# A change to a kernel

A Trainium2 kernel in Tile. Each change is traced through the code before it is run; then its result is given, and at the end why.

## The inputs

From the reference program:

~~~python
D_MODEL = 1024
BATCH = 1
SEQ = 1024
DEPTH = 1
DEC_BATCH = 8
DEC_SEQ = 8
PAST_LEN = 8192
PAGE_SIZE = 128
EPS = 1e-6
POOL_WINDOWS = (2, 4, 8, 16)
N_POOL_GROUPS = len(POOL_WINDOWS)
D_POOL = D_MODEL // 2
POOL_GROUP = D_POOL // N_POOL_GROUPS
POOL_BUF = max(POOL_WINDOWS) - 1
SSM_EXPAND = 2
D_INNER = SSM_EXPAND * D_MODEL
HEAD_DIM = 64
N_HEADS = D_INNER // HEAD_DIM
N_BC_GROUPS = 4
HEADS_PER_GROUP = N_HEADS // N_BC_GROUPS
D_STATE = 128
CONV_W = 4
D_XBC = D_INNER + 2 * N_BC_GROUPS * D_STATE
CHUNK = 128
N_BRANCH = 2
SPLITS = (D_POOL, 2 * D_POOL, 2 * D_POOL + D_INNER, 2 * D_POOL + D_INNER + D_XBC,
          2 * D_POOL + D_INNER + D_XBC + N_HEADS)
IN_COLS = 2 * D_POOL + D_INNER + D_XBC + N_HEADS + N_BRANCH * D_MODEL
kernel_name = "pool_ssd_gated_hybrid_step"
_drawn_inputs = setup_inputs
def setup_inputs(seed: int = 0) -> dict:
    key = jax.random.key(seed)
    ks = jax.random.split(key, 24)
    nrm = lambda k, shape, s: jax.random.normal(k, shape, jnp.float32) * s
    dt0 = jnp.exp(jax.random.uniform(ks[13], (DEPTH, N_HEADS), jnp.float32, np.log(1e-3), np.log(1e-1)))
    return {
        "x_prompt": nrm(ks[0], (BATCH, SEQ, D_MODEL), 1.0),
        "x_sample": nrm(ks[1], (DEC_BATCH, DEC_SEQ, D_MODEL), 1.0),
        "state_pool": nrm(ks[2], (DEPTH, DEC_BATCH, POOL_BUF, D_POOL), 1.0),
        "state_conv": nrm(ks[3], (DEPTH, DEC_BATCH, CONV_W - 1, D_XBC), 1.0),
        "state_ssm": nrm(ks[4], (DEPTH, DEC_BATCH, N_HEADS, HEAD_DIM, D_STATE), 0.5),
        "c_prompt": nrm(ks[5], (BATCH, D_MODEL), 1.0),
        "c_sample": nrm(ks[6], (DEC_BATCH, D_MODEL), 1.0),
        "w_ada": nrm(ks[7], (DEPTH, D_MODEL, 3 * D_MODEL), 0.5 * D_MODEL ** -0.5),
        "b_ada": nrm(ks[8], (DEPTH, 3 * D_MODEL), 0.02),
        "norm_g": 1.0 + nrm(ks[9], (DEPTH, D_MODEL), 0.05),
        "w_in": nrm(ks[10], (DEPTH, D_MODEL, IN_COLS), D_MODEL ** -0.5),
        "conv_w": nrm(ks[11], (DEPTH, CONV_W, D_XBC), CONV_W ** -0.5),
        "conv_b": nrm(ks[12], (DEPTH, D_XBC), 0.02),
        "dt_bias": dt0 + jnp.log(-jnp.expm1(-dt0)),
        "a_log": jnp.log(jax.random.uniform(ks[14], (DEPTH, N_HEADS), jnp.float32, 1.0, 16.0)),
        "d_skip": 1.0 + nrm(ks[15], (DEPTH, N_HEADS), 0.1),
        "ssm_norm_g": 1.0 + nrm(ks[16], (DEPTH, D_INNER), 0.05),
        "pool_w": nrm(ks[17], (DEPTH, N_POOL_GROUPS, POOL_GROUP, POOL_GROUP), POOL_GROUP ** -0.5),
        "pool_scale": 1.0 + nrm(ks[18], (DEPTH, D_POOL), 0.1),
        "w_pool_out": nrm(ks[19], (DEPTH, D_POOL, D_MODEL), D_POOL ** -0.5),
        "w_ssm_out": nrm(ks[20], (DEPTH, D_INNER, D_MODEL), D_INNER ** -0.5),
        "w_o": nrm(ks[21], (DEPTH, D_MODEL, D_MODEL), D_MODEL ** -0.5),
        "final_g": 1.0 + nrm(ks[22], (D_MODEL,), 0.05),
    }
def setup_inputs(seed=0):
    import zlib
    import numpy as np
    out = dict(_drawn_inputs(seed))
    spreads = {}
    factors = {'d_skip': 8.0, 'ssm_norm_g': 7.011, 'pool_scale': 5.987}
    for name, (base, spread) in spreads.items():
        noise = np.random.default_rng([zlib.crc32(name.encode()), seed]).standard_normal(out[name].shape)
        drawn = base * np.exp(spread * noise) if base else spread * noise
        out[name] = __import__('jax').numpy.asarray(drawn.astype(out[name].dtype))
    for name, factor in factors.items():
        out[name] = (out[name] * factor).astype(out[name].dtype)
    return out
~~~

## The kernel

This version passes the check below. Parts that the changes do not touch are left out, as marked.

~~~python
from contextlib import ExitStack
import concourse.bass as bass
import concourse.tile as tile
from concourse import mybir
from concourse.masks import make_identity
from concourse._compat import with_exitstack
F32 = mybir.dt.float32
F32R = mybir.dt.float32r
AF = mybir.ActivationFunctionType
# ... lines 10 to 15 stand in the diff
SEQ = 1024
NB = 8
NS = 64
T = SEQ + NS
DI = 2048
NH = 32
NG = 4
DP = 512
DX = 3072
CH = 128
NC = SEQ // CH
EPS = 1e-6
C_UP, C_ZP, C_Z, C_X, C_DT, C_G = 0, 512, 1024, 3072, 6144, 6176
BLK = ((0, 364), (364, 362), (726, 362))
WINS = (2, 4, 8, 16)
@with_exitstack
def tile_pool_ssd_step(
    ctx: ExitStack, tc: tile.TileContext,
    x_prompt, x_sample, state_pool, state_conv, state_ssm, c_prompt, c_sample,
    w_ada, b_ada, norm_g, w_in, conv_w, conv_b, dt_bias, a_log, d_skip, ssm_norm_g,
    pool_w, pool_scale, w_pool_out, w_ssm_out, w_o, final_g,
    y_prompt, y_sample, new_pool_p, new_conv_p, new_ssm_p, new_pool_s, new_conv_s, new_ssm_s,
):
    nc = tc.nc
    uid = [0]
    def nm(s):
        uid[0] += 1
# ... lines 43 to 49 stand in the diff
    psA = ctx.enter_context(tc.tile_pool(name="psA", bufs=3, space=PSUM))
    psB = ctx.enter_context(tc.tile_pool(name="psB", bufs=5, space=PSUM))
    sp_cm = tc.tile_pool(name="sp", bufs=2)
    sp = sp_cm.__enter__()
    def G(shape, dt=F32):
# ... lines 55 to 60 stand in the diff
        return psA.tile([P, 512], F32, tag="mm", name=nm("mm"))
    def const(shape, name, dt=F32):
# ... lines 63 to 69 stand in the diff
    ident = const([P, P], "ident")
    make_identity(nc, ident)
    mask = sp.tile([P, P], F32, tag="mask", name="mask", bufs=1)
    nc.gpsimd.memset(mask, 1.0)
    nc.gpsimd.affine_select(mask, mask, [[1, P]], ALU.is_ge, 0.0, base=0, channel_multiplier=-1)
    maskS = sp.tile([NS, NB, 8], F32, tag="maskS", name="maskS", bufs=1)
# ... lines 76 to 85 stand in the diff
    nc.gpsimd.memset(eps, EPS)
    rc = const([P, 15], "rc")
    for t in range(15):
        nc.gpsimd.memset(rc[:, t:t + 1], 1.0 / (t + 1))
# ... lines 90 to 126 stand in the diff
    V.tensor_copy(vT, ps[:, :44])
# ... lines 128 to 167 stand in the diff
        V.tensor_tensor(lo, t, hi.bitcast(F32), ALU.subtract)
        hh_.append(hi)
# ... lines 170 to 176 stand in the diff
            lo = wp.tile([P, 4, P], F32R, tag="wlo", name=nm("wlo"))
            act(hi[:, :, :ncols], raw[:, :, :ncols], AF.Copy)
            nc.gpsimd.tensor_tensor(lo[:, :, :ncols], raw[:, :, :ncols], hi[:, :, :ncols].bitcast(F32), ALU.subtract)
            out.append((hi, lo))
        return out
    def gemm(w, rh, rl, nk, done, ncols=P):
        for bi, (o, n) in enumerate(BLK):
            ps = PA()
            for k in range(nk):
                hi, lo = w[k // 4]
                a, b = hi[:, k % 4, :ncols], lo[:, k % 4, :ncols]
# ... lines 188 to 285 stand in the diff
            act(o15[:, 1], ps[:NS, P:2 * P], AF.Copy)
            store_(new_pool_p[0, 0, :, gi * P:(gi + 1) * P], o15[:15, 0])
            store_(new_pool_s[0, :, 7:15, gi * P:(gi + 1) * P], o15[:, 1])
            a = up
            av = us
            for l in range(L):
                st = 1 << l
                o0 = 2 * st - 1
                b = G([P, 15 + SEQ])
                bv = sm.tile([P, NB, 23], F32, tag="bv", name=nm("bv"), bufs=2)
                V.tensor_tensor(b[:, o0:], a[:, o0:15 + SEQ], a[:, o0 - st:15 + SEQ - st], ALU.add)
                V.tensor_tensor(bv[:, :, o0:], av[:, :, o0:], av[:, :, o0 - st:23 - st], ALU.add)
                a, av = b, bv
# ... lines 299 to 302 left out
            V.tensor_tensor(e[:, :wn - 1], a[:, 15:15 + wn - 1], rc[:, :wn - 1], ALU.mult)
            V.tensor_tensor(d[:, :wn - 1], e[:, :wn - 1], up[:, 15:15 + wn - 1], ALU.subtract)
            V.scalar_tensor_tensor(d[:, SEQ:].rearrange("p (b t) -> p b t", t=8), av[:, :, 15:], 1.0 / wn,
                                   us[:, :, 15:], ALU.mult, ALU.subtract)
            y = G([P, T])
            for o, n in BLK:
                ps = PB()
                mm(ps[:, :n], pwt[:, gi, :], d[:, o:o + n], start=True, stop=True)
                act(y[:, o:o + n], ps[:, :n], AF.Copy, scale=pscl[:, gi:gi + 1])
            yp_[gi] = y
        return run
    def zp_unit(gi):
        def run(w):
# ... lines 316 to 322 stand in the diff
            act(hi, y, AF.Copy)
# ... lines 324 to 347 stand in the diff
            sg = G([P, T])
            def done(o, n, ps):
                act(sg[:, o:o + n], ps[:, :n], AF.Sigmoid)
            proj(w, done)
            store_(gs_d[m], sg)
        return run
    gate_d = dr.tile([NB + 1, D], F32, tag="gate_d", name="gate_d")
    def gate_unit():
        pg = [PB(), PB()]
        for k in range(KT):
            wg = G([P, D])
            load(wg, w_ada[0, k * P:(k + 1) * P, 2 * D:3 * D])
            for half in range(2):
                mm(pg[half][:9, :], scT[:, k, :], wg[:, half * 512:half * 512 + 512], start=(k == 0), stop=(k == KT - 1))
        bg = G([NB + 1, D])
        load(bg, b_ada[0, 2 * D:3 * D].partition_broadcast(NB + 1))
        for half in range(2):
            s = slice(half * 512, half * 512 + 512)
            V.tensor_tensor(bg[:, s], bg[:, s], pg[half][:9, :], ALU.add)
# ... lines 367 to 373 stand in the diff
            load(stc, state_conv[0, :, :, mc * P:(mc + 1) * P].rearrange("b t c -> (b t) c"))
            ps = PB()
            nc.tensor.transpose(ps[:, :24], stc, ident[:24, :24])
            act(rsm[:, :, 0:3], ps[:, :24].rearrange("p (b t) -> p b t", t=3), AF.Copy)
            def done(o, n, ps):
                e = min(o + n, SEQ) - o
                act(rp[:, 3 + o:3 + o + e], ps[:, :e], AF.Copy)
                if e < n:
                    act(rsm[:, :, 3:11], ps[:, e:n].rearrange("p (b t) -> p b t", t=8), AF.Copy)
            proj(w, done)
            t27 = sm.tile([P, 27], F32, tag="t27", name=nm("t27"), bufs=2)
            nc.gpsimd.tensor_copy(t27[:, 0:3], rp[:, SEQ:SEQ + 3])
            nc.gpsimd.tensor_copy(t27[:, 3:27].rearrange("p (b t) -> p b t", t=3), rsm[:, :, 8:11])
            ps = PB()
            nc.tensor.transpose(ps[:27, :P], t27, ident)
            o27 = sm.tile([27, P], F32, tag="o27", name=nm("o27"), bufs=2)
            act(o27, ps[:27, :P], AF.Copy)
            store_(new_conv_p[0, 0, :, mc * P:(mc + 1) * P], o27[0:3])
            store_(new_conv_s[0, :, :, mc * P:(mc + 1) * P], o27[3:27])
            d = G([P, T])
            dv = d[:, SEQ:].rearrange("p (b t) -> p b t", t=8)
            V.tensor_scalar(d[:, :SEQ], rp[:, 0:SEQ], cvT[:, mc:mc + 1], cvT[:, 96 + mc:97 + mc], ALU.mult, ALU.add)
            V.tensor_scalar(dv, rsm[:, :, 0:8], cvT[:, mc:mc + 1], cvT[:, 96 + mc:97 + mc], ALU.mult, ALU.add)
            for k in range(1, 4):
                cw = cvT[:, 24 * k + mc:24 * k + mc + 1]
                V.scalar_tensor_tensor(d[:, :SEQ], rp[:, k:k + SEQ], cw, d[:, :SEQ], ALU.mult, ALU.add)
                V.scalar_tensor_tensor(dv, rsm[:, :, k:k + 8], cw, dv, ALU.mult, ALU.add)
            act(d, d, AF.Silu)
            store(d)
        return run
    xt_ = [None] * 16
# ... lines 405 to 410 left out
    def ssd_chunk(g, c):
# ... lines 412 to 414 left out
        dec = sp.tile([P, 8, P], F32, tag="dec", name=nm("dec"))
        load(dec[:S, :, :S], acs_d[8 * g:8 * g + 8, o:o + S].partition_broadcast(S))
        if c > 0:
            E2 = sp.tile([P, 4, P], F32, tag="E2", name=nm("E2"))
# ... lines 419 to 421 left out
        px = PB()
# ... lines 423 to 425 left out
        xd = sp.tile([P, 8, 64], F32, tag="xd", name=nm("xd"))
        xw = sp.tile([P, 8, 64], F32, tag="xw", name=nm("xw"), bufs=1)
        V.tensor_tensor(xd[:S], pxv, dtT[:S, c, 8 * g:8 * g + 8].unsqueeze(2).to_broadcast([S, 8, 64]), ALU.mult)
        V.tensor_tensor(xw[:S], pxv, wdT[:S, c, 8 * g:8 * g + 8].unsqueeze(2).to_broadcast([S, 8, 64]), ALU.mult)
        pb = PB()
# ... lines 431 to 436 left out
        V.tensor_tensor(cb[:S, :S], pc[:S, :S],
                        mask[:S, :S] if c < NC else maskS.rearrange("p b i -> p (b i)"), ALU.mult)
        for h in range(8):
            V.tensor_scalar(dec[:S, h, :S], dec[:S, h, :S], acT[:S, c, 8 * g + h:8 * g + h + 1], 0.0,
                            ALU.subtract, ALU.min)
        act(dec[:S, :, :S], dec[:S, :, :S], AF.Exp)
        V.tensor_tensor(dec[:S, :, :S], dec[:S, :, :S], cb[:S, :S].unsqueeze(1).to_broadcast([S, 8, S]), ALU.mult)
        pi = PB()
        for h in range(8):
            q, hh = divmod(h, 2)
            mm(pi[64 * hh:64 * hh + 64, q * S:(q + 1) * S], xd[:S, h, :], dec[:S, h, :S], start=True, stop=True)
        if c == NC:
            pn = PB()
            Bb = sp.tile([P, 8, P], F32, tag="dec", name=nm("Bb"))[:NS]
# ... lines 451 to 456 stand in the diff
                for q in range(4):
                    nc.tensor.transpose(pt[:, q * P:(q + 1) * P], h0[:, q, :], ident)
                hT = sp.tile([P, 512], F32, tag="hT", name=nm("hT"), bufs=1)
                act(hT, pt, AF.Copy)
                for q in range(4):
                    mm(pn[:, q * S + 8 * b:q * S + 8 * b + 8], hT[:, q * P:(q + 1) * P],
                       Cf[:, o + 8 * b:o + 8 * b + 8], start=True, stop=True)
                pu = PB()
                for q in range(4):
                    mm(pu[:, q * P:(q + 1) * P], xw[:S, 2 * q:2 * q + 2, :], Bb[:, b, :], start=True, stop=True)
                for q in range(4):
                    V.scalar_tensor_tensor(h0[:, q, :], h0[:, q, :], E2[:, q, 8 * b + 7:8 * b + 8],
                                           pu[:, q * P:(q + 1) * P], ALU.mult, ALU.add)
# ... lines 470 to 474 left out
        if c > 0:
            t = sp.tile([P, 4, P], F32, tag="yt", name=nm("yt"), bufs=1)
            V.tensor_tensor(t[:, :, :S], pn[:, :4 * S].rearrange("p (q i) -> p q i", i=S), E2[:, :, :S], ALU.mult)
            V.tensor_tensor(t[:, :, :S], pi[:, :4 * S].rearrange("p (q i) -> p q i", i=S), t[:, :, :S], ALU.add)
            ysrc = [t[:, q, :S] for q in range(4)]
        else:
            ysrc = [pi[:, q * S:(q + 1) * S] for q in range(4)]
        for q in range(4):
            xm = xt_[4 * g + q][:, o:o + S]
            V.scalar_tensor_tensor(xm, xm, Dv[:, 4 * g + q:4 * g + q + 1], ysrc[q], ALU.mult, ALU.add)
        if c < NC:
            pu = PB()
            mm(pu, bt, xw.rearrange("p h d -> p (h d)"), start=True, stop=True)
            hn = sp.tile([P, 512], F32, tag="hst", name=nm("hst"))
            if c == 0:
# ... lines 490 to 496 stand in the diff
                pt = PB()
                for q in range(4):
                    nc.tensor.transpose(pt[:, q * P:(q + 1) * P], hn[:, q * P:(q + 1) * P], ident)
                fo = sp.tile([P, 4, P], F32, tag="h0", name=nm("fo"), bufs=2)
                act(fo, pt.rearrange("p (q n) -> p q n", n=P), AF.Copy)
                store_(new_ssm_p[0, 0, 8 * g:8 * g + 8].rearrange("(q h) p n -> (h p) q n", h=2), fo)
    SPILL = (0, 1)
    mpool = []
    def M(shape=(P, T), dt=F32):
        return mpool[0].tile(list(shape), dt, tag="m", name=nm("m"))
    y_d = {m: dr.tile([P, T], F32, tag=f"y{m}", name=f"y{m}") for g in SPILL for m in range(4 * g, 4 * g + 4)}
    def spill(g):
        if g in SPILL:
            for m in range(4 * g, 4 * g + 4):
# ... lines 511 to 537 stand in the diff
        return (wcols(C_Z + m * P), z_unit(m))
    def group(g):
        o = []
        for q in range(4):
            mc = 4 * g + q
            o.append((wcols(C_X + mc * P), conv_unit(mc, put(xt_, mc))))
        o.append((wcols(C_X + (16 + g) * P), conv_unit(16 + g, put(Bt_, g))))
        o.append((wcols(C_X + (20 + g) * P), conv_unit(20 + g, put(Ct_, g))))
        return o
# ... lines 547 to 553 stand in the diff
        out, j = [], 0
        for i, u in enumerate(main):
            out.append(u)
            e = (i + 1) * len(side) // len(main)
            out += side[j:e]
            j = e
# ... lines 560 to 580 stand in the diff
    nxt = 0
    done_w = 0
    for i, (pf, run) in enumerate(units):
        if pf is not None:
            while nxt < len(widx) and nxt <= done_w + AHEAD:
                pend[widx[nxt]] = units[widx[nxt]][0]()
                nxt += 1
            done_w += 1
            run(pend.pop(i))
        else:
            run(None)
    rstd = sq_acc
    for o, n in BLK:
        ps = PB()
# ... lines 595 to 623 stand in the diff
        ms.append(mt)
    wo = []
    for k in range(8):
        hi, lo = H([P, D]), (G([P, D], F32R) if k < 6 else M((P, D), F32R))
        for half in range(2):
            c = slice(half * 512, half * 512 + 512)
            raw = wp.tile([P, 512], F32, tag="raw", name=nm("raw"))
            load(raw, w_o[0, k * P:(k + 1) * P, c])
            act(hi[:, c], raw, AF.Copy)
            V.tensor_tensor(lo[:, c], raw, hi[:, c].bitcast(F32), ALU.subtract)
# ... lines 634 to 640 stand in the diff
        ml.append(lo)
    fg = M((P, D))
    load(fg, final_g.partition_broadcast(P))
    gp_ = M((P, D))
    load(gp_, gate_d[0:1, :].squeeze(0).partition_broadcast(P))
    gsm = M((P, D))
    for b in range(NB):
        load(gsm[8 * b:8 * b + 8, :], gate_d[b + 1:b + 2, :].squeeze(0).partition_broadcast(8))
    sso = const([P, 9], "sso")
    for i in range(9):
        n = P if i < 8 else NS
        xt = M((P, D))
        load(xt[:n], x_prompt[0, i * P:(i + 1) * P, :] if i < 8 else x_sample.rearrange("b t d -> (b t) d"))
        gt = gp_ if i < 8 else gsm
        r = M((P, D))
        for half in range(2):
# ... lines 657 to 676 left out
def kernel(**inputs):
    import numpy as _np
    import concourse.bacc as _bacc
    from concourse.bass_utils import run_bass_kernel_spmd as _run
    nc = _bacc.Bacc("TRN2", target_bir_lowering=False, num_devices=1)
    arrays, args = {}, []
    for name in _INS:
        a = _np.ascontiguousarray(inputs[name])
        arrays[f"in_{name}"] = a
        args.append(nc.dram_tensor(f"in_{name}", a.shape, mybir.dt.from_np(a.dtype), kind="ExternalInput").ap())
# ... lines 687 to 693 stand in the diff
~~~

## The check

Each version is built for the chip and then run in the instruction-level simulator with its race detector on. The run must end, and the outputs must be finite and agree with the reference within bounds. A version can fail by a data race, a semaphore race, a deadlock, NaN or inf, wrong values, a read of memory that it has not written, or a refusal by the build. The simulator fills memory that was never written with NaN and refuses most reads of bytes that still belong to an earlier tile. Tile gives a tile its slot at its first write; tiles of one tag take their slots in the order in which the code first writes them, while other ready work may be reordered; a deadlock over slots is found when the kernel is built.

## Change 1, to the kernel above

~~~diff
--- before.py
+++ after.py
@@ -10,6 +10,8 @@
 ALU = mybir.AluOpType
 PSUM = bass.MemoryType.PSUM
 DRAM = bass.MemoryType.DRAM
+PRI = 0
+TCKW = dict(schedule_with_timeline_sim=True)
 P = 128
 D = 1024
 KT = D // P
@@ -43,7 +45,7 @@
         return f"{s}_{uid[0]}"
     cp = ctx.enter_context(tc.tile_pool(name="cp", bufs=1))
     hp = ctx.enter_context(tc.tile_pool(name="hp", bufs=16))
-    gp = ctx.enter_context(tc.tile_pool(name="gp", bufs=14))
+    gp = ctx.enter_context(tc.tile_pool(name="gp", bufs=13))
     wp = ctx.enter_context(tc.tile_pool(name="wp", bufs=3))
     sm = ctx.enter_context(tc.tile_pool(name="sm", bufs=2))
     dr = ctx.enter_context(tc.tile_pool(name="dr", bufs=1, space=DRAM))
@@ -55,6 +57,8 @@
         return gp.tile(shape, dt, tag="G", name=nm("G"))
     def H(shape, dt=F32R):
         return hp.tile(shape, dt, tag="H", name=nm("H"))
+    def R(shape=(P, T), dt=F32):
+        return sp.tile(list(shape), dt, tag="rp", name=nm("rp"), bufs=3)
     def PB():
         return psB.tile([P, 512], F32, tag="ps", name=nm("ps"))
     def PA():
@@ -63,7 +67,6 @@
         return cp.tile(shape, dt, tag=name, name=name)
     load = nc.sync.dma_start
     store_ = nc.scalar.dma_start
-    ctx.enter_context(tc.manual_schedule(engines={mybir.EngineType.SP}))
     mm = nc.tensor.matmul
     act = nc.scalar.activation
     V = nc.vector
@@ -76,10 +79,12 @@
     nc.gpsimd.memset(maskS, 1.0)
     nc.gpsimd.affine_select(maskS, maskS, [[8, NB], [1, 8]], ALU.is_ge, 0.0, base=0, channel_multiplier=-1)
     nc.gpsimd.affine_select(maskS, maskS, [[-8, NB], [0, 8]], ALU.is_ge, 0.0, base=0, channel_multiplier=1)
+    blkS = sp.tile([NS, NS], F32, tag="blkS", name="blkS", bufs=1)
     blk = const([NS, NB], "blk")
     nc.gpsimd.memset(blk, 1.0)
     nc.gpsimd.affine_select(blk, blk, [[-8, NB]], ALU.is_ge, 0.0, base=0, channel_multiplier=1)
     nc.gpsimd.affine_select(blk, blk, [[8, NB]], ALU.is_ge, 0.0, base=7, channel_multiplier=-1)
+    nc.gpsimd.tensor_copy(blkS.rearrange("p (b i) -> p b i", i=8), blk.unsqueeze(2).to_broadcast([NS, NB, 8]))
     ones = const([P, P], "ones")
     nc.gpsimd.memset(ones, 1.0)
     eps = const([P, 1], "eps")
@@ -90,37 +95,25 @@
     c9 = G([NB + 1, D])
     load(c9[0:1, :], c_prompt)
     load(c9[1:NB + 1, :], c_sample)
-    act(c9, c9, AF.Silu)
     xr = []
     for i in range(9):
         n = P if i < 8 else NS
-        xt = G([P, D])
+        xt = H([P, D], F32)
         load(xt[:n], x_prompt[0, i * P:(i + 1) * P, :] if i < 8 else x_sample.rearrange("b t d -> (b t) d"))
         xr.append((xt, n))
-    va = sp.tile([120, P], F32, tag="va", name="va", bufs=2)
-    load(va[0:96, :], conv_w[0].rearrange("k (m p) -> (k m) p", p=P))
-    load(va[96:120, :], conv_b[0].rearrange("(m p) -> m p", p=P))
-    vb = sp.tile([44, P], F32, tag="va", name="vb", bufs=2)
-    load(vb[0:16, :], b_ada[0, 0:2048].rearrange("(m p) -> m p", p=P))
-    load(vb[16:24, :], norm_g[0].rearrange("(m p) -> m p", p=P))
-    load(vb[24:40, :], ssm_norm_g[0].rearrange("(m p) -> m p", p=P))
-    load(vb[40:44, :], pool_scale[0].rearrange("(m p) -> m p", p=P))
-    dtb = const([NH, 2], "dtb")
-    load(dtb[:, 0:1], dt_bias[0].rearrange("(h o) -> h o", o=1))
-    load(dtb[:, 1:2], a_log[0].rearrange("(h o) -> h o", o=1))
-    Dv = const([P, 16], "Dv")
-    for hh in range(2):
-        load(Dv[64 * hh:64 * hh + 64, :], d_skip[0].rearrange("(m h) -> h m", h=2)[hh].partition_broadcast(64),
-             allow_slow_non_contiguous=True)
+        if i == 1:
+            va = sp.tile([120, P], F32, tag="va", name="va", bufs=2)
+            vb = sp.tile([44, P], F32, tag="va", name="vb", bufs=2)
+            store_(vb[0:16, :], b_ada[0, 0:2048].rearrange("(m p) -> m p", p=P))
+            store_(vb[16:24, :], norm_g[0].rearrange("(m p) -> m p", p=P))
+            store_(vb[24:40, :], ssm_norm_g[0].rearrange("(m p) -> m p", p=P))
+            store_(vb[40:44, :], pool_scale[0].rearrange("(m p) -> m p", p=P))
+    act(c9, c9, AF.Silu)
     scT = const([P, KT, NB + 1], "scT")
     ps = PB()
     for k in range(KT):
         nc.tensor.transpose(ps[:, k * 9:k * 9 + 9], c9[:, k * P:(k + 1) * P], ident[:9, :9])
     V.tensor_copy(scT, ps[:, :72].rearrange("p (k b) -> p k b", b=9))
-    cvT = sp.tile([P, 120], F32, tag="cvT", name="cvT", bufs=1)
-    ps = PB()
-    nc.tensor.transpose(ps[:, :120], va, ident[:120, :120])
-    V.tensor_copy(cvT, ps[:, :120])
     vT = const([P, 44], "vT")
     ps = PB()
     nc.tensor.transpose(ps[:, :44], vb, ident[:44, :44])
@@ -128,40 +121,47 @@
     bs1 = const([P, KT], "bs1")
     V.tensor_scalar(bs1, vT[:, 8:16], 1.0, None, ALU.add)
     gn = vT[:, 16:24]
-    gss = vT[:, 24:40]
+    gss_ = vT[:, 24:40]
     pscl = vT[:, 40:44]
+    def ada_load(k):
+        o = []
+        for half in range(2):
+            wa = sp.tile([P, KT, P], F32, tag="dec", name=nm("ada")) if half else R([P, KT, P])
+            load(wa, w_ada[0, :, half * D + k * P: half * D + (k + 1) * P].rearrange("(k p) c -> p k c", p=P))
+            o.append(wa)
+        return o
     ss = const([P, 9], "ss")
-    V.memset(ss, 1.0)
+    rs = const([P, 9], "rs")
+    xT = [G([P, T]) for k in range(KT)]
     sqj = G([P, D])
     for i, (xt, n) in enumerate(xr):
         act(sqj[:n], xt[:n], AF.Square, accum_out=ss[:n, i:i + 1])
-    rs = const([P, 9], "rs")
-    act(rs, ss, AF.Sqrt, bias=eps, scale=1.0 / D)
-    V.reciprocal(rs, rs)
-    for i, (xt, n) in enumerate(xr):
+        act(rs[:n, i:i + 1], ss[:n, i:i + 1], AF.Sqrt, bias=eps[:n], scale=1.0 / D)
+        V.reciprocal(rs[:n, i:i + 1], rs[:n, i:i + 1])
         V.tensor_scalar(xt[:n], xt[:n], rs[:n, i:i + 1], None, ALU.mult)
+        for h in range(2):
+            px = PB()
+            for j in range(4):
+                k = 4 * h + j
+                nc.tensor.transpose(px[:, j * P:j * P + n], xt[:n, k * P:(k + 1) * P], ident[:n, :n])
+            for j in range(4):
+                if j % 2:
+                    V.tensor_copy(xT[4 * h + j][:, i * P:i * P + n], px[:, j * P:j * P + n])
+                else:
+                    act(xT[4 * h + j][:, i * P:i * P + n], px[:, j * P:j * P + n], AF.Copy)
     hh_, hl_ = [], []
-    for k in range(KT):
+    def h_unit(k, wa):
         pm = PB()
         for half in range(2):
-            wa = G([P, KT, P])
-            load(wa, w_ada[0, :, half * D + k * P: half * D + (k + 1) * P].rearrange("(k p) c -> p k c", p=P))
             for kk in range(KT):
-                mm(pm[:, half * 9:half * 9 + 9], wa[:, kk, :], scT[:, kk, :], start=(kk == 0), stop=(kk == KT - 1))
+                mm(pm[:, half * 9:half * 9 + 9], wa[half][:, kk, :], scT[:, kk, :], start=(kk == 0), stop=(kk == KT - 1))
         md = sm.tile([P, 2, 9], F32, tag="md", name=nm("md"))
         V.tensor_scalar(md[:, 0, :], pm[:, 0:9], vT[:, k:k + 1], None, ALU.add)
         V.tensor_scalar(md[:, 1, :], pm[:, 9:18], bs1[:, k:k + 1], gn[:, k:k + 1], ALU.add, ALU.mult)
-        t = G([P, T])
-        for half in range(2):
-            px = PB()
-            for j in range(4):
-                nc.tensor.transpose(px[:, j * P:(j + 1) * P], xr[half * 4 + j][0][:, k * P:(k + 1) * P], ident)
-            V.tensor_scalar(t[:, half * 512:half * 512 + 512], px, md[:, 1, 0:1], md[:, 0, 0:1], ALU.mult, ALU.add)
-        px = PB()
-        nc.tensor.transpose(px[:, :NS], xr[8][0][:NS, k * P:(k + 1) * P], ident[:NS, :NS])
+        t = xT[k]
+        V.tensor_scalar(t[:, :SEQ], t[:, :SEQ], md[:, 1, 0:1], md[:, 0, 0:1], ALU.mult, ALU.add)
         ts_ = t[:, SEQ:].rearrange("p (b i) -> p b i", i=8)
-        V.tensor_tensor(ts_, px[:, :NS].rearrange("p (b i) -> p b i", i=8),
-                        md[:, 1, 1:9].unsqueeze(2).to_broadcast([P, NB, 8]), ALU.mult)
+        V.tensor_tensor(ts_, ts_, md[:, 1, 1:9].unsqueeze(2).to_broadcast([P, NB, 8]), ALU.mult)
         V.tensor_tensor(ts_, ts_, md[:, 0, 1:9].unsqueeze(2).to_broadcast([P, NB, 8]), ALU.add)
         hi, lo = H([P, T]), H([P, T])
         act(hi, t, AF.Copy)
@@ -170,7 +170,8 @@
         hl_.append(lo)
     def prep(src, nk, ncols=P):
         out = []
-        for k0 in range(0, nk, 4):
+        with tc.high_priority(PRI):
+          for k0 in range(0, nk, 4):
             raw = wp.tile([P, 4, P], F32, tag="raw", name=nm("raw"))
             load(raw[:, :, :ncols], src[k0 * P:(k0 + 4) * P, :].rearrange("(k p) c -> p k c", p=P))
             hi = wp.tile([P, 4, P], F32R, tag="whi", name=nm("whi"))
@@ -188,98 +189,134 @@
                 mm(ps[:ncols, :n], a, rh[k][:, o:o + n], start=(k == 0), stop=False)
                 mm(ps[:ncols, :n], a, rl[k][:, o:o + n], start=False, stop=False)
                 mm(ps[:ncols, :n], b, rh[k][:, o:o + n], start=False, stop=(k == nk - 1))
-            done(o, n, ps)
+            with tc.high_priority(PRI):
+                done(o, n, ps)
     def proj(w, done, ncols=P):
         gemm(w, hh_, hl_, KT, done, ncols)
+    def first_proj(ws, dones):
+        pss = [[PA() for _ in BLK], [PB() for _ in BLK]]
+        wa = [ada_load(0), ada_load(1)]
+        for k in range(KT):
+            h_unit(k, wa.pop(0))
+            if k + 2 < KT:
+                wa.append(ada_load(k + 2))
+            for w, pb in zip(ws, pss):
+                hi, lo = w[k // 4]
+                a, b = hi[:, k % 4, :], lo[:, k % 4, :]
+                for (o, n), ps in zip(BLK, pb):
+                    mm(ps[:, :n], a, hh_[k][:, o:o + n], start=(k == 0), stop=False)
+                    mm(ps[:, :n], a, hl_[k][:, o:o + n], start=False, stop=False)
+                    mm(ps[:, :n], b, hh_[k][:, o:o + n], start=False, stop=(k == KT - 1))
+        for done, pb in zip(dones, pss):
+            for (o, n), ps in zip(BLK, pb):
+                done(o, n, ps)
     def wcols(c0, n=P):
         return lambda: prep(w_in[0, :, c0:c0 + n], KT, n)
+    def late_loads():
+        load(va[0:96, :], conv_w[0].rearrange("k (m p) -> (k m) p", p=P))
+        load(va[96:120, :], conv_b[0].rearrange("(m p) -> m p", p=P))
+        load(dtb[:, 0:1], dt_bias[0].rearrange("(h o) -> h o", o=1))
+        for hh in range(2):
+            load(Dv[64 * hh:64 * hh + 64, :], d_skip[0].rearrange("(m h) -> h m", h=2)[hh].partition_broadcast(64),
+                 allow_slow_non_contiguous=True)
+        ps = PB()
+        nc.tensor.transpose(ps[:, :120], va, ident[:120, :120])
+        V.tensor_copy(cvT, ps[:, :120])
+    dtb = const([NH, 2], "dtb")
+    Dv = const([P, 16], "Dv")
+    cvT = sp.tile([P, 120], F32, tag="cvT", name="cvT", bufs=1)
     acs_d = dr.tile([NH, T], F32, tag="acs_d", name="acs_d")
     E_d = dr.tile([NH, T], F32, tag="E_d", name="E_d")
-    el_d = dr.tile([NH, NC], F32, tag="el_d", name="el_d")
     dtT = sp.tile([P, 9, NH], F32, tag="dtT", name="dtT", bufs=1)
     acT = sp.tile([P, 9, NH], F32, tag="acT", name="acT", bufs=1)
     wdT = sp.tile([P, 9, NH], F32, tag="wdT", name="wdT", bufs=1)
-    Elb = sp.tile([P, NH, NC], F32, tag="Elb", name="Elb", bufs=1)
+    Elb = sp.tile([P, NC, NH], F32, tag="Elb", name="Elb", bufs=1)
     def dt_unit(w):
         s = G([NH, T])
         def done(o, n, ps):
             act(s[:, o:o + n], ps[:NH, :n], AF.Identity, bias=dtb[:, 0:1])
         proj(w, done, NH)
-        r = G([NH, T])
-        V.tensor_scalar(r, s, 0.0, None, ALU.max)
-        act(s, s, AF.Abs)
-        act(s, s, AF.Exp, scale=-1.0)
-        q = G([NH, T])
-        V.tensor_scalar(q, s, 2.0, None, ALU.add)
+        F = 9 * NH
+        ps = PB()
+        V.memset(ps[NS:, 8 * NH:F], 0.0)
+        for c in range(9):
+            n = P if c < 8 else NS
+            nc.tensor.transpose(ps[:n, c * NH:(c + 1) * NH], s[:, c * P:c * P + n], ident[:NH, :NH])
+        x = G([P, F])
+        V.tensor_copy(x, ps[:, :F])
+        r, e, q, s2, p = G([P, F]), G([P, F]), G([P, F]), G([P, F]), G([P, F])
+        V.tensor_scalar(r, x, 0.0, None, ALU.max)
+        act(e, x, AF.Abs)
+        act(e, e, AF.Exp, scale=-1.0)
+        V.tensor_scalar(q, e, 2.0, None, ALU.add)
         V.reciprocal(q, q)
-        V.tensor_tensor(s, s, q, ALU.mult)
-        s2 = q
-        V.tensor_tensor(s2, s, s, ALU.mult)
-        p = G([NH, T])
+        V.tensor_tensor(e, e, q, ALU.mult)
+        V.tensor_tensor(s2, e, e, ALU.mult)
         V.tensor_scalar(p, s2, 1.0 / 17, None, ALU.mult)
         for kk in (15, 13, 11, 9, 7, 5, 3):
             V.scalar_tensor_tensor(p, p, 1.0 / kk, s2, ALU.add, ALU.mult)
-        V.scalar_tensor_tensor(p, p, 1.0, s, ALU.add, ALU.mult)
-        dt = r
+        V.scalar_tensor_tensor(p, p, 1.0, e, ALU.add, ALU.mult)
+        dt = dtT.rearrange("p c h -> p (c h)")
         V.scalar_tensor_tensor(dt, p, 2.0, r, ALU.mult, ALU.add)
-        An = dtb[:, 1:2]
-        act(An, An, AF.Exp)
-        V.tensor_scalar(An, An, -1.0, None, ALU.mult)
-        a = s
-        V.tensor_scalar(a, dt, An, None, ALU.mult)
-        rm = q
-        V.memset(rm, 1.0)
-        V.memset(rm[:, 0:SEQ].rearrange("p (c j) -> p c j", j=CH)[:, :, 0:1], 0.0)
-        V.memset(rm[:, SEQ:].rearrange("p (c j) -> p c j", j=8)[:, :, 0:1], 0.0)
-        ac = p
-        V.tensor_tensor_scan(ac, rm, a, 0.0, ALU.mult, ALU.add)
-        store_(acs_d, ac)
-        E = a
-        act(E, ac, AF.Exp)
+        A = sp.tile([P, NH], F32, tag="A", name="A", bufs=1)
+        load(A, a_log[0].partition_broadcast(P))
+        act(A, A, AF.Exp)
+        a = q
+        V.scalar_tensor_tensor(a.rearrange("p (c h) -> p c h", h=NH), dtT, -1.0,
+                               A.unsqueeze(1).to_broadcast([P, 9, NH]), ALU.mult, ALU.mult)
+        pa = PB()
+        mm(pa[:, :256], mask, a[:, :256], start=True, stop=True)
+        mm(pa[:NS, 256:F], maskS.rearrange("p b i -> p (b i)"), a[:NS, 256:F], start=True, stop=True)
+        pt = PB()
+        mm(pt[:, :256], ones, a[:, :256], start=True, stop=True)
+        mm(pt[:NS, 256:F], blkS, a[:NS, 256:F], start=True, stop=True)
+        ac = acT.rearrange("p c h -> p (c h)")
+        wd = wdT.rearrange("p c h -> p (c h)")
+        for n, f in ((P, slice(0, 256)), (NS, slice(256, F))):
+            V.tensor_copy(ac[:n, f], pa[:n, f])
+            V.tensor_tensor(wd[:n, f], pt[:n, f], ac[:n, f], ALU.subtract)
+            act(wd[:n, f], wd[:n, f], AF.Exp)
+            V.tensor_tensor(wd[:n, f], wd[:n, f], dt[:n, f], ALU.mult)
+        act(Elb.rearrange("p c h -> p (c h)"), pt[:, :256], AF.Exp)
+        at = s
+        for c0 in range(0, 9, 4):
+            cs = range(c0, min(c0 + 4, 9))
+            n = sum(P if c < 8 else NS for c in cs)
+            ps = PB()
+            for c in cs:
+                m = P if c < 8 else NS
+                nc.tensor.transpose(ps[:NH, (c - c0) * P:(c - c0) * P + m], acT[:m, c, :], ident[:m, :m])
+            V.tensor_copy(at[:, c0 * P:c0 * P + n], ps[:NH, :n])
+        store_(acs_d, at)
+        E = G([NH, T])
+        act(E, at, AF.Exp)
         store_(E_d, E)
-        el = const([NH, NC], "el")
-        V.tensor_copy(el, E[:, 0:SEQ].rearrange("p (c j) -> p c j", j=CH)[:, :, CH - 1])
-        store_(el_d, el)
-        load(Elb, el_d.partition_broadcast(P))
-        wd = q
-        for o, n, j in ((0, SEQ, CH), (SEQ, NS, 8)):
-            av = ac[:, o:o + n].rearrange("p (c j) -> p c j", j=j)
-            V.tensor_tensor(wd[:, o:o + n].rearrange("p (c j) -> p c j", j=j),
-                            av[:, :, j - 1:j].to_broadcast([NH, n // j, j]), av, ALU.subtract)
-        act(wd, wd, AF.Exp)
-        V.tensor_tensor(wd, wd, dt, ALU.mult)
-        for src, dst in ((dt, dtT), (ac, acT), (wd, wdT)):
-            ps = PB()
-            for c in range(9):
-                n = P if c < 8 else NS
-                nc.tensor.transpose(ps[:n, c * NH:(c + 1) * NH], src[:, c * P:c * P + n], ident[:NH, :NH])
-            V.tensor_copy(dst[:, 0:8, :], ps[:, :256].rearrange("p (c h) -> p c h", h=NH))
-            V.tensor_copy(dst[:NS, 8, :], ps[:NS, 256:288])
-    sp_in = G([120, DP])
-    load(sp_in, state_pool[0].rearrange("b t c -> (b t) c"))
-    load(new_pool_s[0, :, 0:7, :], state_pool[0, :, 8:15, :])
-    pwt = G([P, 4, P])
-    load(pwt, pool_w[0].rearrange("g c d -> c g d"))
+    pwt = sp.tile([P, 4, P], F32, tag="E2", name="pwt")
+    def pool_loads():
+        load(pwt, pool_w[0].rearrange("g c d -> c g d"))
+        load(new_pool_s[0, :, 0:7, :], state_pool[0, :, 8:15, :])
     ph_, pl_, yp_ = [None] * 4, [None] * 4, [None] * 4
-    def u_unit(gi):
+    def u_unit(gi, pj=None):
         def run(w):
             L = gi + 1
             up = G([P, 15 + SEQ])
             us = sm.tile([P, NB, 23], F32, tag="us", name=nm("us"), bufs=1)
-            V.memset(up[:, 0:15], 0.0)
-            ps = PB()
-            nc.tensor.transpose(ps[:, :120], sp_in[:, gi * P:(gi + 1) * P], ident[:120, :120])
-            act(us[:, :, 0:15], ps[:, :120].rearrange("p (b t) -> p b t", t=15), AF.Copy)
+            stp = sm.tile([120, P], F32, tag="stc", name=nm("stp"), bufs=2)
+            load(stp, state_pool[0, :, :, gi * P:(gi + 1) * P].rearrange("b t c -> (b t) c"))
             def done(o, n, ps):
                 e = min(o + n, SEQ) - o
                 act(up[:, 15 + o:15 + o + e], ps[:, :e], AF.Copy)
                 if e < n:
                     act(us[:, :, 15:23], ps[:, e:n].rearrange("p (b t) -> p b t", t=8), AF.Copy)
-            proj(w, done)
+            yield done
+            V.memset(up[:, 0:15], 0.0)
+            ps = PB()
+            nc.tensor.transpose(ps[:, :120], stp, ident[:120, :120])
+            V.tensor_copy(us[:, :, 0:15], ps[:, :120].rearrange("p (b t) -> p b t", t=15))
+            u64 = sm.tile([P, NB, 8], F32, tag="u64", name=nm("u64"), bufs=1)
+            nc.gpsimd.tensor_copy(u64, us[:, :, 15:23])
             ps = PB()
             nc.tensor.transpose(ps[:15, :P], up[:, SEQ:SEQ + 15], ident)
-            u64 = sm.tile([P, NB, 8], F32, tag="u64", name=nm("u64"), bufs=1)
-            nc.gpsimd.tensor_copy(u64, us[:, :, 15:23])
             nc.tensor.transpose(ps[:NS, P:2 * P], u64.rearrange("p b t -> p (b t)"), ident)
             o15 = sm.tile([NS, 2, P], F32, tag="o15", name=nm("o15"), bufs=1)
             act(o15[:15, 0], ps[:15, :P], AF.Copy)
@@ -316,7 +353,7 @@
             sz = G([P, T])
             def done(o, n, ps):
                 act(sz[:, o:o + n], ps[:, :n], AF.Silu)
-            proj(w, done)
+            yield done
             y = yp_[gi]
             V.tensor_tensor(y, y, sz, ALU.mult)
             hi, lo = G([P, T], F32R), G([P, T], F32R)
@@ -324,24 +361,42 @@
             V.tensor_tensor(lo, y, hi.bitcast(F32), ALU.subtract)
             ph_[gi], pl_[gi] = hi, lo
         return run
+    def projected(f):
+        def run(w):
+            it = f(w)
+            done = next(it)
+            proj(w, done)
+            for _ in it:
+                pass
+        return run
+    def first_unit(w):
+        ws = w
+        its = [u_unit(0)(None), zp_unit(0)(None)]
+        first_proj(ws, [next(it) for it in its])
+        for it in its:
+            for _ in it:
+                pass
     gs_d = [dr.tile([P, T], F32, tag=f"gs{m}", name=f"gs{m}") for m in range(8)]
     m1_d = [dr.tile([P, T], F32, tag=f"m1{m}", name=f"m1{m}") for m in range(8)]
-    gsig = [None] * 8
+    P_d = [dr.tile([P, T], F32, tag=f"P{m}", name=f"P{m}") for m in range(8)]
+    def P_unit(m):
+        def run(w):
+            pt = G([P, T])
+            def done(o, n, ps):
+                V.tensor_copy(pt[:, o:o + n], ps[:, :n])
+            gemm(w, ph_, pl_, 4, done)
+            store_(P_d[m], pt)
+        return run
     def gpool_unit(m):
         def run(w):
+            pt = R()
+            load(pt, P_d[m])
             sg = G([P, T])
             def done(o, n, ps):
                 act(sg[:, o:o + n], ps[:, :n], AF.Sigmoid)
+                nc.gpsimd.tensor_tensor(pt[:, o:o + n], pt[:, o:o + n], sg[:, o:o + n], ALU.mult)
             proj(w, done)
-            gsig[m] = sg
-        return run
-    def P_unit(m):
-        def run(w):
-            sg = gsig[m]
-            def done(o, n, ps):
-                V.tensor_tensor(sg[:, o:o + n], sg[:, o:o + n], ps[:, :n], ALU.mult)
-            gemm(w, ph_, pl_, 4, done)
-            store_(m1_d[m], sg)
+            store_(m1_d[m], pt)
         return run
     def gssm_unit(m):
         def run(w):
@@ -367,7 +422,7 @@
         store_(gate_d, bg)
     def conv_unit(mc, store):
         def run(w):
-            rp = sp.tile([P, 3 + SEQ], F32, tag="rp", name=nm("rp"))
+            rp = R([P, 3 + SEQ])
             rsm = sm.tile([P, NB, 11], F32, tag="rsm", name=nm("rsm"), bufs=2)
             V.memset(rp[:, 0:3], 0.0)
             stc = sm.tile([24, P], F32, tag="stc", name=nm("stc"), bufs=2)
@@ -451,6 +506,8 @@
             V.tensor_tensor(Bb, bt[:S].unsqueeze(1).to_broadcast([NS, NB, P]),
                             blk.unsqueeze(2).to_broadcast([NS, NB, P]), ALU.mult)
             for b in range(NB):
+                if b % 2 == 0:
+                    yield
                 h0 = sp.tile([P, 4, P], F32, tag="h0", name=nm("h0"), bufs=2)
                 load(h0, state_ssm[0, b, 8 * g:8 * g + 8].rearrange("(q h) p n -> (h p) q n", h=2))
                 pt = PB()
@@ -490,7 +547,7 @@
                 act(hn, pu, AF.Copy)
             else:
                 V.tensor_tensor(hn.rearrange("p (h d) -> p h d", d=64), hst[g].rearrange("p (h d) -> p h d", d=64),
-                                Elb[:, 8 * g:8 * g + 8, c:c + 1].to_broadcast([P, 8, 64]), ALU.mult)
+                                Elb[:, c, 8 * g:8 * g + 8].unsqueeze(2).to_broadcast([P, 8, 64]), ALU.mult)
                 V.tensor_tensor(hn, hn, pu, ALU.add)
             hst[g] = hn
             if c == NC - 1:
@@ -511,27 +568,30 @@
                 store_(y_d[m], xt_[m])
                 xt_[m] = None
     sq_acc = cp.tile([P, T], F32, tag="sqacc", name="sqacc")
+    v_d = {m: dr.tile([P, T], F32, tag=f"v{m}", name=f"v{m}") for m in y_d}
     def z_unit(m):
         def run(w):
             y = xt_[m]
             if y is None:
-                y = M()
+                y = R()
                 load(y, y_d[m])
-                xt_[m] = y
             sz = G([P, T])
             def done(o, n, ps):
                 act(sz[:, o:o + n], ps[:, :n], AF.Silu)
             proj(w, done)
             V.tensor_tensor(y, y, sz, ALU.mult)
-            if m == 8:
+            if m == 0:
                 act(sq_acc, y, AF.Square)
             else:
                 act(sz, y, AF.Square)
                 nc.gpsimd.tensor_tensor(sq_acc, sq_acc, sz, ALU.add)
+            if m in v_d:
+                store_(v_d[m], y)
         return run
-    def gpair(m):
-        return [(wcols(C_G + m * P), gpool_unit(m)),
-                (lambda: prep(w_pool_out[0, :, m * P:(m + 1) * P], 4), P_unit(m))]
+    def Pu(m):
+        return (lambda: prep(w_pool_out[0, :, m * P:(m + 1) * P], 4), P_unit(m))
+    def gpo(m):
+        return (wcols(C_G + m * P), gpool_unit(m))
     def gss(m):
         return (wcols(C_G + D + m * P), gssm_unit(m))
     def zt(m):
@@ -547,7 +607,10 @@
     def plain(f):
         return (None, lambda w: f())
     def ssd_list(g):
-        l = [plain(lambda c=c: ssd_chunk(g, c)) for c in (0, 1, 2, 3, 8, 4, 5, 6, 7)]
+        l = []
+        for c in (0, 1, 2, 3, 8, 4, 5, 6, 7):
+            it = ssd_chunk(g, c)
+            l += [plain(lambda it=it: next(it, None))] * (5 if c == NC else 1)
         l.append(plain(lambda: spill(g)))
         return l
     def weave(main, side):
@@ -560,21 +623,25 @@
         return out
     def close_sp():
         sp_cm.__exit__(None, None, None)
-        mpool.append(ctx.enter_context(tc.tile_pool(name="mp", bufs=11)))
-    units = [(wcols(C_DT, NH), dt_unit)]
-    for gi in range(4):
-        units.append((wcols(C_UP + gi * P), u_unit(gi)))
-        units.append((wcols(C_ZP + gi * P), zp_unit(gi)))
-    for m in range(8):
-        units += gpair(m)
+        mpool.append(ctx.enter_context(tc.tile_pool(name="mp", bufs=12)))
+    units = [(lambda: [wcols(C_UP)(), wcols(C_ZP)()], first_unit)]
+    units.append(plain(pool_loads))
+    for gi in range(1, 4):
+        units.append((wcols(C_UP + gi * P), projected(u_unit(gi))))
+        units.append((wcols(C_ZP + gi * P), projected(zp_unit(gi))))
+        if gi == 1:
+            units.append(plain(late_loads))
+    units.append((wcols(C_DT, NH), dt_unit))
+    units += [Pu(m) for m in range(8)]
     units += group(0)
     units.append(plain(gate_unit))
-    units += weave([gss(m) for m in range(4)] + group(1), ssd_list(0))
-    units += weave([gss(m) for m in range(4, 8)] + group(2), ssd_list(1))
-    units += weave(group(3), ssd_list(2))
-    units += weave([zt(m) for m in range(8, 12)], ssd_list(3))
+    gt = [gpo(m) for m in range(8)] + [gss(m) for m in range(8)]
+    units += weave(gt[0:5] + group(1), ssd_list(0))
+    units += weave(gt[5:10] + group(2), ssd_list(1))
+    units += weave(gt[10:16] + group(3), ssd_list(2))
+    units += weave([zt(m) for m in range(12)], ssd_list(3))
     units.append(plain(close_sp))
-    units += [zt(m) for m in range(12, 16)] + [zt(m) for m in range(8)]
+    units += [zt(m) for m in range(12, 16)]
     AHEAD = 1
     pend = {}
     widx = [i for i, u in enumerate(units) if u[0] is not None]
@@ -595,29 +662,32 @@
         mm(ps[:, :n], ones, sq_acc[:, o:o + n], start=True, stop=True)
         act(rstd[:, o:o + n], ps[:, :n], AF.Sqrt, bias=eps, scale=1.0 / DI)
     V.reciprocal(rstd, rstd)
-    yh, yl = [], []
-    for m in range(16):
-        hi, lo = H([P, T]), (M(dt=F32R) if m in (6, 7, 8) else G([P, T], F32R))
+    yh, yl = [None] * 16, [None] * 16
+    KO = list(range(8, 16)) + list(range(8))
+    for m in KO:
+        if m in v_d:
+            xt_[m] = M()
+            load(xt_[m], v_d[m])
+        hi, lo = H([P, T]), (M(dt=F32R) if m in (5, 6, 7) else G([P, T], F32R))
         act(hi, xt_[m], AF.Copy, scale=vT[:, 24 + m:25 + m])
         V.scalar_tensor_tensor(lo, xt_[m], vT[:, 24 + m:25 + m], hi.bitcast(F32), ALU.mult, ALU.subtract)
-        yh.append(hi)
-        yl.append(lo)
+        yh[m], yl[m] = hi, lo
     ms = []
     for m in range(8):
         w = prep(w_ssm_out[0, :, m * P:(m + 1) * P], 16)
-        r = G([P, T])
+        r = M()
         load(r, gs_d[m])
         nc.gpsimd.tensor_tensor(r, r, rstd, ALU.mult)
-        mt = M() if m < 7 else G([P, T])
+        mt = M()
         load(mt, m1_d[m])
         pss = [PA() for _ in BLK]
-        for k in range(16):
+        for k in KO:
             hi, lo = w[k // 4]
             a, b = hi[:, k % 4, :], lo[:, k % 4, :]
             for bi, (o, n) in enumerate(BLK):
-                mm(pss[bi][:, :n], a, yh[k][:, o:o + n], start=(k == 0), stop=False)
+                mm(pss[bi][:, :n], a, yh[k][:, o:o + n], start=(k == KO[0]), stop=False)
                 mm(pss[bi][:, :n], a, yl[k][:, o:o + n], start=False, stop=False)
-                mm(pss[bi][:, :n], b, yh[k][:, o:o + n], start=False, stop=(k == 15))
+                mm(pss[bi][:, :n], b, yh[k][:, o:o + n], start=False, stop=(k == KO[-1]))
         for bi, (o, n) in enumerate(BLK):
             V.tensor_tensor(r[:, o:o + n], pss[bi][:, :n], r[:, o:o + n], ALU.mult)
             V.tensor_tensor(mt[:, o:o + n], mt[:, o:o + n], r[:, o:o + n], ALU.add)
@@ -634,7 +704,7 @@
         wo.append((hi, lo))
     mh, ml = [], []
     for k in range(8):
-        hi, lo = H([P, T]), (G([P, T], F32R) if k < 7 else M(dt=F32R))
+        hi, lo = H([P, T]), G([P, T], F32R)
         act(hi, ms[k], AF.Copy)
         V.tensor_tensor(lo, ms[k], hi.bitcast(F32), ALU.subtract)
         mh.append(hi)
@@ -687,7 +757,7 @@
     for i, (shape, dtype) in enumerate(_OUTS):
         dt = mybir.dt.from_np(_np.dtype(dtype))
         args.append(nc.dram_tensor(f"out_{i}", shape, dt, kind="ExternalOutput").ap())
-    with tile.TileContext(nc) as tc:
+    with tile.TileContext(nc, **TCKW) as tc:
         tile_pool_ssd_step(tc, *args)
     r = _run(nc, [arrays], core_ids=[0])
     return tuple(r.results[0][f"out_{i}"] for i in range(len(_OUTS)))
~~~

### Trace

1. Hunks in order.
   - `PRI`, `TCKW`: scheduler options. `gp` goes from 14 to 13 slots of tag G.
   - `R()` gives sp tag "rp" 3 slots. The SP manual schedule goes.
   - `blkS` is new. `xr` tiles move to tag H. Small loads move to `late_loads`.
   - `xT` (8 G tiles) is filled by transposes; `ada_load` uses "rp" and "dec"; `h_unit` works in place.
   - `prep` and `done` sit under `high_priority(PRI)`. `first_proj` holds 3 psA and 3 psB banks.
   - `dt_unit` is rewritten in transposed layout, with G tiles s, x, r, e, q, s2, p, E. `Elb` becomes `[P, NC, NH]`.
   - `pwt` goes to tag "E2", `stp` to "stc". Units become generators.
   - `P_unit` stores to `P_d`; `gpool_unit` loads it. z tiles for m<8 go to `v_d`.
   - The unit order changes: `dt_unit` now follows all u/zp units and precedes `Pu(0..7)`.
   - mp gets 12 slots; `KO` orders the `w_ssm_out` contraction.

2. Does the H tag hold? Nine `xt = H([P, D], F32)` tiles are live, and the last read of each is its transpose loop, before any `hi, lo = H([P, T]), H([P, T])`. As they free, 16 hi/lo tiles take 16 slots. `ss` is no longer memset, but every read is `ss[:n, i:i + 1]`, written by `accum_out` just before. Closed.

3. Is `xT` fully written? For i=0..7, columns i*128..i*128+127; for i=8, n=64, columns 1024..1087. Each px bank holds four transposes of at most 128 columns. All 1088 columns are written before `h_unit` reads them.

4. Do the weights of the first unit fit in 3 slots? The prefetch writes whi tiles UP0, UP1, ZP0, ZP1, then two for the next unit. UP0, UP1, ZP0 take the slots. Trips k=0..3 read `w[0]` of both weights: UP0 and ZP0. After k=3 both free, ZP1 enters, and k=4..7 read UP1 and ZP1. Later acts of `h_unit` may be placed ahead of the waiting ZP1 conversion. No cycle.

5. PSUM in `first_proj`: psA holds 3 accumulators, psB holds 3 of 5, and `pm` needs one. `pm` for k=7 takes whichever of the two others is free. Each accumulator has its own bank, so no `start=True` of another group clears its bits. Within `pm`, half 1 starts after half 0 has stopped; by the Trainium skill's PSUM page, the flag clears bits and not data, so half 0 survives. Closed.

6. ada tiles: "dec" has 2 slots, "rp" 3. `ada_load(k + 2)` comes after `h_unit(k)`, whose matmuls release pair k. At most two pairs are live. Closed.

7. Values in `dt_unit`. `V.memset(ps[NS:, 8 * NH:F], 0.0)` covers partitions 64..127 of columns 256..287, and transpose c=8 covers partitions 0..63, so `x` reads no unwritten byte. `mask[k,i]=1` for i>=k, so `mm(pa, mask, a)` is the cumulative sum over the chunk. `maskS` gives it within blocks of 8, `ones` and `blkS` the totals. `wd = exp(total - ac) * dt` is the old quantity. `Elb[:, c, heads]` is exp of the chunk total, and its reader has the new index order. The back transposes write 512, 512 and 64 columns, 1088 in all. Values agree.

8. G slots in `dt_unit`. What is already held on entry? Each zp unit does `hi, lo = G([P, T], F32R), G([P, T], F32R)` and `ph_[gi], pl_[gi] = hi, lo`. The units run gi=0 in `first_unit`, then gi=1,2,3, then `units.append((wcols(C_DT, NH), dt_unit))`, then `units += [Pu(m) for m in range(8)]`. The readers are `gemm(w, ph_, pl_, 4, done)` in `P_unit`, for m=0..7, all after `dt_unit`. So 8 G slots are held throughout it.

9. The tiles of `dt_unit` in order of first write, with lifetimes:
   - `s`: written by `done`, read by the transposes, and then `at = s` is written and read near the end. It is one tile with one lifetime. Held: 9.
   - `x`: read by `r` and by the Abs. Held: 10.
   - `r`: read last by the `dt` line. Held: 11.
   - `e`: read last by `V.scalar_tensor_tensor(p, p, 1.0, e, ...)`. Held: 12. `x` then frees: 11.
   - `q`: used by the reciprocal, then `a = q` is written and read by the `pa`/`pt` matmuls. Held: 12.
   - `s2`: read last in the kk loop. Held: 13.
   - `p`: first write is `V.tensor_scalar(p, s2, 1.0 / 17, None, ALU.mult)`. It needs a 14th slot; `gp` has 13.

10. Can any of the 13 free without `p`?
   - `s2` needs the kk loop, which writes `p`.
   - `e` needs the last polynomial line, which reads `p`.
   - `r` needs `dt`, computed from `p`.
   - `q` needs `a`, computed from `dtT`, which is `dt`.
   - `s` needs `at`, copied from a transpose of `acT`, computed from `a`.

   All five wait on `p`.

11. Can reordering free a ph/pl tile? Every one of them is read by all eight P units. `P_unit(0)` writes `pt = G([P, T])`, a tile of the same tag whose first write comes after that of `p`, so it cannot take a slot first. Its matmuls could fill a few PSUM banks, but without `pt` those are not evacuated, and `P_unit(7)` is never reached. No held slot frees. The wait is a cycle: `p` waits for a slot whose release depends on `p`, or on P units queued behind it.

12. Is the peak real, or does the 14-slot constant contradict it? The earlier code ran `dt_unit` first, with few G tiles held (s, r, q, p), so no such sum arose. Now 8+6=14 against 13. The small shape `[P, F]` gives no relief, since `G()` puts every shape under tag="G".

13. Other G peaks: u_unit(3) holds 6 ph/pl tiles plus up, a, and in turn b or d and y, within 13. zp_unit(3) needs at most 6+4=10.

14. Space at the end: hp 69632 + gp 56576 + wp 18432 + mp 52224 = 196864 bytes, against about 212992. cp with `sqacc` is about 6 KiB and the visible sm tags about 7 KiB, so it fits. For the sp phase, "rp" grows by at most 3*4352-2*4108=4840 bytes and G shrinks by 4352; `blkS` and `A` add 384. The net is under 1 KiB, but the full total cannot be formed since some lines are left out.

15. Rest: `z_unit` now squares m=0 first, and zt(0) leads the list. `P_d` and `v_d` are stored before they are loaded in code order. `KO` starts and stops once per bank. `it=it` binds each chunk generator, with five steps for chunk 8: four yields and the tail. No further fault shows.

16. Weighing: the values, PSUM use and weight slots hold. The G tag needs 14 slots at the first write of `p` with 13 available, on every schedule, because nothing held can be released before it. The forecast is a deadlock over slots, found when the kernel is built.

Verdict before the run: it deadlocks (chance of passing: 4 in 100).

### Result

The version deadlocked.

~~~text
DeadlockException: Deadlock detected!
Tile h0_588_3843 (needed by I-3844, InstDMACopy from kernel.py::512) is waiting for a slot of tag 'h0' of pool 'sp' (bufs=2); all of that tag's slots are held by h0_563_3679, h0_567_3702.
Tile rp_387_2549 (needed by I-2551, InstMemset from kernel.py::427) is waiting for a slot of tag 'rp' of pool 'sp' (bufs=3); all of that tag's slots are held by rp_336_2195, rp_353_2313, rp_370_2431.
Tile stc_372_2434 (needed by I-2435, InstDMACopy from kernel.py::429) is waiting for a slot of tag 'stc' of pool 'sm' (bufs=2); all of that tag's slots are held by stc_338_2198, stc_355_2316.
Tile mm_282_1834 (needed by I-1835, InstMatmult from kernel.py::189) is waiting for a slot of tag 'mm' of pool 'psA' (bufs=3); all of that tag's slots are held by mm_275_1784, mm_276_1798, mm_277_1812.
Tile G_264_1721 (needed by I-1729, InstTensorScalarPtr from kernel.py::255) is waiting for a slot of tag 'G' of pool 'gp' (bufs=13); all of that tag's slots are held by G_128_906, G_129_907, G_166_1137, G_167_1138, G_207_1378, G_208_1379, G_249_1615, G_250_1616, G_254_1625, G_260_1717, G_261_1718, G_262_1719, G_263_1720.
Tile whi_293_1929 (needed by I-1931, InstActivation from kernel.py::179) is waiting for a slot of tag 'whi' of pool 'wp' (bufs=3); all of that tag's slots are held by whi_272_1779, whi_279_1829, whi_286_1879.
Tile raw_313_2077 (needed by I-2078, InstDMACopy from kernel.py::176) is waiting for a slot of tag 'raw' of pool 'wp' (bufs=3); all of that tag's slots are held by raw_292_1927, raw_299_1977, raw_306_2027.
If the tiles on a line above must be live at the same time, raise bufs= for their tag or give some of them another tag.
  line 760, in kernel: with tile.TileContext(nc, **TCKW) as tc:
~~~

## Trying a fix

Steps 8 to 10 hold: G_264_1721 is `p`, first written at kernel.py::255; the 13 held tiles are eight `ph_`/`pl_`, then `s` (G_254_1625) and `r`, `e`, `q`, `s2` (G_260_1717 to G_263_1720). Letting `r` live in `dtT` frees one slot. The tail repeats the slip: six `wo` and eight `ml` tiles make 14.

~~~diff
--- before.py
+++ after.py
@@ -245,5 +245,6 @@
         x = G([P, F])
         V.tensor_copy(x, ps[:, :F])
-        r, e, q, s2, p = G([P, F]), G([P, F]), G([P, F]), G([P, F]), G([P, F])
+        r = dtT.rearrange("p c h -> p (c h)")
+        e, q, s2, p = G([P, F]), G([P, F]), G([P, F]), G([P, F])
         V.tensor_scalar(r, x, 0.0, None, ALU.max)
         act(e, x, AF.Abs)
@@ -705,5 +706,5 @@
     mh, ml = [], []
     for k in range(8):
-        hi, lo = H([P, T]), G([P, T], F32R)
+        hi, lo = H([P, T]), (G([P, T], F32R) if k < 6 else M(dt=F32R))
         act(hi, ms[k], AF.Copy)
         V.tensor_tensor(lo, ms[k], hi.bitcast(F32), ALU.subtract)
~~~

`dt_unit` now peaks at 8 + 5 = 13 G tiles, and `dt` overwrites `r` element by element in place. In the tail G holds 6 + 6 = 12, and mp holds 2 + 2 + 3 = 7 of 12, leaving five for the left-out lines, as before the change. No pool grows. The remaining risk is a fault later than the deadlock, in the long gate and z phases or the sp to mp hand-over, and the unseen lines. Chance of passing: 80 in 100.

The patched version read memory that it had not written, or went out of bounds.

~~~text
RuntimeError: Attempt to read data for sbuf tensor pwt_382 (id: 47) accessed memory that's uninitialized
~~~

### A second try, on top of the first

The first fault is gone: the build found no deadlock, and the run shows another fault behind it. The message names `pwt_382`, a tile read while still unwritten. The change leaves its only load in `pool_loads`, queued by `units.append(plain(pool_loads))` after `first_unit`. But `first_unit` drains `u_unit(0)` to its end, and that body issues `mm(ps[:, :n], pwt[:, gi, :], d[:, o:o + n], start=True, stop=True)` for gi=0. The three reads therefore precede the write in code order, and no dependence can make them wait for it. The load must come before the generators are drained. Calling it right after `first_proj` keeps it behind the ada loads in code order, as the late placement intends. `late_loads` needs no move: `cvT`, `dtb` and `Dv` are first read in later units.

~~~diff
--- before.py
+++ after.py
@@ -375,4 +375,5 @@
         its = [u_unit(0)(None), zp_unit(0)(None)]
         first_proj(ws, [next(it) for it in its])
+        pool_loads()
         for it in its:
             for _ in it:
@@ -627,5 +628,4 @@
         mpool.append(ctx.enter_context(tc.tile_pool(name="mp", bufs=12)))
     units = [(lambda: [wcols(C_UP)(), wcols(C_ZP)()], first_unit)]
-    units.append(plain(pool_loads))
     for gi in range(1, 4):
         units.append((wcols(C_UP + gi * P), projected(u_unit(gi))))
~~~

All four groups of `pwt` are now written before the first matmul that reads them. The tile takes one of two free "E2" slots and leaves after `u_unit(3)`, before any chunk needs both. Slot counts and space stay as they built. `new_pool_s` rows 0 to 6 stay disjoint from the rows that `u_unit` stores. The remaining risk is a later value or read fault that this early stop hid, mainly in `dt_unit` and in left-out lines. Chance of passing: 85 in 100.

The patched version passed the check.

The run confirms that the slot wait and the unwritten `pwt` read are both gone and the values hold; the patched version was not run on a chip. It cures both, the second by placing the load ahead of its readers in code order. It gives up the separate scratch tile for `r` and the separate unit for `pool_loads`. The tail hunk was tested by no run alone. "leaving five for the left-out lines" is false: `xt` and `r`, both `M((P, D))`, share those five.

## Why change 1 failed

Two rules decide. The check's slot rule, with the message, has a tile keep its slot until its last access, so tiles live together need as many slots as they are, whatever their shapes. Before the change `dt_unit` ran ahead of every pair, with 14 slots and four tiles of its own. In the tail, six `wo` and seven `ml` lo tiles made 13 of 14; the change makes it 14 against 13, likely a deadlock too, since the final loop that reads them is left out.

The second rule is that a read waits for writes issued before it in code order. A write that the code issues later gives it no data, and the check refuses most reads of unwritten bytes, this matmul's among them. Before the change `load(pwt, ...)` stood in straight code ahead of all the units. The change wraps it in `pool_loads` and queues that behind `first_unit`, which already runs the whole body of `u_unit(0)`.

On a chip. The build stops while the instructions are being ordered, so no program exists and nothing reaches a chip.

The trace in hindsight. The forecast of a deadlock was right; steps 8 to 11 decided it.
Step 15, "No further fault shows", is false. The first patched run stopped on `pwt`: step 1 notes its new tag, but no step compares its load with the read in `first_unit`. The trace also misses the tail: six `wo` lo tiles (`k < 6`) and all eight `ml` lo tiles make 14 against 13, which step 13 leaves out. That is likely a deadlock, but no run shows it, since the first patch already moved two `ml` tiles to mp.
The passing run supports steps 4 to 7: weight slots, banks, ada tiles and values held. It also shows that the space left open in step 14 suffices. The list in step 12 of the G tiles held before the change leaves out `sp_in` and `pwt`, which were loaded ahead of all the units; the count of 14 against 13 does not rest on it.

To carry over. When a change moves a unit behind others that leave tiles in a shared tag, moves tiles into that tag, or lowers its `bufs`, count the live tiles at every first write of the tag, down to the last phase, and do not stop at the first shortage. When it moves a load into a unit of its own, check that this unit comes before the first reader in code order.
